# A change to a kernel

A Trainium2 kernel in Tile. Each change is traced through the code before it is run; then its result is given, and at the end why.

## The inputs

From the reference program:

~~~python
D_MODEL = 1024
BATCH = 1
SEQ = 512
DEPTH = 2
CHUNK = 64
QBLK = 128
POOL_WIDTH = D_MODEL
POOL_GROUPS = 4
POOL_GROUP = POOL_WIDTH // POOL_GROUPS
POOL_WINDOWS = (2, 4, 8, 16)
DIFF_QK_DIM = 128
DIFF_V_DIM = 2 * DIFF_QK_DIM
DIFF_HEADS = D_MODEL // DIFF_V_DIM
DIFF_QK_WIDTH = DIFF_HEADS * 2 * DIFF_QK_DIM
DIFF_V_WIDTH = DIFF_HEADS * DIFF_V_DIM
ROT_DIM = DIFF_QK_DIM // 4
ROPE_THETA = 500000.0
N_BRANCHES = 2
IN_WIDTH = POOL_WIDTH + 2 * DIFF_QK_WIDTH + DIFF_V_WIDTH + N_BRANCHES * D_MODEL
FFN_HIDDEN = -(-8 * D_MODEL // (3 * 256)) * 256
NORM_EPS = 1e-6
kernel_name = "hybrid_pool_diffattn_gated_block"
_drawn_inputs = setup_inputs
def setup_inputs(seed: int = 0) -> dict:
    key = jax.random.key(seed)
    ks = jax.random.split(key, 16)
    f32 = jnp.float32
    nrm = lambda k, shp, std: jax.random.normal(k, shp, f32) * std
    return {
        "x": jax.random.normal(ks[0], (BATCH, SEQ, D_MODEL), f32),
        "norm1_g": 1.0 + nrm(ks[1], (DEPTH, D_MODEL), 0.02),
        "w_in": nrm(ks[2], (DEPTH, D_MODEL, IN_WIDTH), D_MODEL ** -0.5),
        "q_norm_g": 1.0 + nrm(ks[3], (DEPTH, DIFF_QK_DIM), 0.02),
        "k_norm_g": 1.0 + nrm(ks[4], (DEPTH, DIFF_QK_DIM), 0.02),
        "lam_q1": nrm(ks[5], (DEPTH, DIFF_QK_DIM), 0.1),
        "lam_k1": nrm(ks[6], (DEPTH, DIFF_QK_DIM), 0.1),
        "lam_q2": nrm(ks[7], (DEPTH, DIFF_QK_DIM), 0.1),
        "lam_k2": nrm(ks[8], (DEPTH, DIFF_QK_DIM), 0.1),
        "subln_g": 1.0 + nrm(ks[9], (DEPTH, DIFF_V_DIM), 0.02),
        "pool_w": nrm(ks[10], (DEPTH, POOL_GROUPS, POOL_GROUP, POOL_GROUP), POOL_GROUP ** -0.5),
        "pool_scale": 1.0 + nrm(ks[11], (DEPTH, POOL_WIDTH), 0.02),
        "w_out": nrm(ks[12], (DEPTH, D_MODEL, D_MODEL), D_MODEL ** -0.5),
        "norm2_g": 1.0 + nrm(ks[13], (DEPTH, D_MODEL), 0.02),
        "w_ffn_in": nrm(ks[14], (DEPTH, D_MODEL, 2 * FFN_HIDDEN), D_MODEL ** -0.5),
        "w_ffn_out": nrm(ks[15], (DEPTH, FFN_HIDDEN, D_MODEL), FFN_HIDDEN ** -0.5),
    }
def setup_inputs(seed=0):
    import zlib
    import numpy as np
    out = dict(_drawn_inputs(seed))
    spreads = {}
    factors = {'q_norm_g': 6.743,
     'k_norm_g': 6.864,
     'lam_k2': 4.866,
     'subln_g': 5.255,
     'pool_scale': 4.975,
     'norm2_g': 3.154}
    for name, (base, spread) in spreads.items():
        noise = np.random.default_rng([zlib.crc32(name.encode()), seed]).standard_normal(out[name].shape)
        drawn = base * np.exp(spread * noise) if base else spread * noise
        out[name] = __import__('jax').numpy.asarray(drawn.astype(out[name].dtype))
    for name, factor in factors.items():
        out[name] = (out[name] * factor).astype(out[name].dtype)
    return out
~~~

## The kernel

This version passes the check below.

~~~python
import heapq
import math
from contextlib import ExitStack
import concourse.bass as bass
import concourse.tile as tile
from concourse import mybir
from concourse.masks import make_identity
from concourse._compat import with_exitstack
F32 = mybir.dt.float32
F32R = mybir.dt.float32r
AF = mybir.ActivationFunctionType
ALU = mybir.AluOpType
AX = mybir.AxisListType
PSUM = bass.MemoryType.PSUM
P = 128
D = 1024
S = 512
L = 2
NT = S // P
KD = D // P
QK = 128
VD = 256
CHUNK = 64
ROT = 32
HALF = ROT // 2
THETA = 500000.0
FF = 2816
EPS = 1e-6
WINDOWS = (2, 4, 8, 16)
MASKED = -3.0e38
ROUNDS = ((0, 8), (8, 16), (16, 22))
R_QG, R_LAM, R_SG = 0, 256, 768
ORDER = (3, 2, 1, 0)
HIDDEN_AT = {0: ("qk", 4), 4: ("v", 2), 6: ("u", 2), 8: ("m", 2), 10: ("qk", 4), 14: ("v", 2), 16: ("u", 2), 18: ("m", 2),
             20: ("qk", 4)}
QK_WAIT, SCORE_WAIT, PROB_WAIT, AV_WAIT, NORM_WAIT, MERGE_WAIT = 20400, 33600, 25200, 11400, 15000, 15000
def weight_plan():
    plan = []
    def block(name, layer, cols, k0=0, k1=KD):
        for k in range(k0, k1, 2):
            plan.append((name, layer, k, cols))
    def span(*parts):
        return [c for a, n in parts for c in range(a, a + n)]
    def qk(j):
        return span((1024 + 256 * j, 256), (2048 + 256 * j, 256))
    def vg(j):
        return span((3072 + 256 * j, 256), (5120 + 256 * j, 256))
    def ug(j):
        return span((256 * j, 256), (4096 + 256 * j, 256))
    for layer in range(L):
        def out(heads):
            for cb in range(2):
                for j in heads:
                    block("w_out", layer, span((512 * cb, 512)), 2 * j, 2 * j + 2)
        for i, j in enumerate(ORDER):
            block("w_in", layer, qk(j))
            if i >= 2:
                out(ORDER[i - 2:i - 1])
            block("w_in", layer, vg(j))
            if i:
                block("w_in", layer, ug(ORDER[i - 1]))
        block("w_in", layer, ug(ORDER[3]))
        out(ORDER[2:])
        def ffn_in(f):
            block("w_ffn_in", layer, span((P * f, 256), (FF + P * f, 256)))
        def ffn_out(f0, f1):
            for cb in range(2):
                block("w_ffn_out", layer, span((512 * cb, 512)), f0, f1)
        for r, (f0, f1) in enumerate(ROUNDS):
            for f in range(f0, f1, 2):
                ffn_in(f)
                if r and f == f0:
                    ffn_out(*ROUNDS[r - 1])
        ffn_out(*ROUNDS[-1])
    return plan
@with_exitstack
def trunk_kernel(
    ctx: ExitStack,
    tc: tile.TileContext,
    x: bass.AP,
    wts: bass.AP,
    pool_w: bass.AP,
    gains: bass.AP,
    rows: bass.AP,
    scales: bass.AP,
    tables: bass.AP,
    out: bass.AP,
):
    nc = tc.nc
    const = ctx.enter_context(tc.tile_pool(name="const", bufs=1))
    sb = ctx.enter_context(tc.tile_pool(name="sb", bufs=1))
    ps = ctx.enter_context(tc.tile_pool(name="ps", bufs=1, space=PSUM))
    def mm_ps():
        return ps.tile([P, 512], F32, name="mm", tag="mm", bufs=3)
    def s_ps():
        return ps.tile([P, 512], F32, name="sc", tag="sc", bufs=2)
    def tr_ps():
        return ps.tile([P, 512], F32, name="tr", tag="tr", bufs=2)
    oy = ps.tile([P, 2, VD], F32, name="oy", tag="oy")
    turns = [0]
    def o_ps():
        turns[0] += 1
        return oy[:, turns[0] % 2, :]
    res = [sb.tile([P, D], F32, name=f"res{t}", tag=f"res{t}") for t in range(NT)]
    ident = const.tile([P, P], F32, name="ident")
    mhalf = const.tile([P, 4], F32, name="mhalf")
    scale = const.tile([P, L * KD], F32, name="scale")
    tab = const.tile([P, 2 * NT * ROT + 4 * 16], F32, name="tab")
    cos_t = tab[:, :NT * ROT].rearrange("p (t r) -> p t r", t=NT)
    sin_t = tab[:, NT * ROT:2 * NT * ROT].rearrange("p (t r) -> p t r", t=NT)
    inv_t = tab[:, 2 * NT * ROT:].rearrange("p (j c) -> p j c", j=4)
    qkg = [const.tile([P, 2 * QK], F32, name=f"qkg{i}") for i in range(L)]
    sg = [const.tile([P, VD], F32, name=f"sg{i}") for i in range(L)]
    lams = [sb.tile([P, 2, 2, QK], F32, name="lv", tag="up", bufs=2) for i in range(L)]
    neglam = [const.tile([P, 1], F32, name=f"nl{i}") for i in range(L)]
    def spread(row):
        return row.partition_broadcast(P)
    def lambdas():
        for layer in range(L):
            lam_init = 0.8 - 0.6 * math.exp(-0.3 * layer)
            lv, nl = lams[layer], neglam[layer]
            lp = sb.tile([P, 2, QK], F32, name="lp", tag="qn", bufs=3)
            nc.vector.tensor_mul(lp, lv[:, :, 0, :], lv[:, :, 1, :])
            l2 = const.tile([P, 2], F32, name=f"l2{layer}")
            nc.vector.tensor_reduce(l2, lp, axis=AX.X, op=ALU.add)
            nc.scalar.activation(l2, l2, AF.Exp)
            nc.vector.tensor_sub(nl, l2[:, 1:2], l2[:, 0:1])
            nc.vector.tensor_scalar_add(nl, nl, -lam_init)
    plan = weight_plan()
    at = [0]
    def split(hi, lo, src):
        ins = nc.scalar.copy(hi, src)
        nc.vector.tensor_sub(lo, src, hi.bitcast(F32))
        return ins
    def split_half(hi, lo, src):
        nc.scalar.activation(hi, src, AF.Copy, scale=0.5)
        nc.vector.scalar_tensor_tensor(lo, src, 0.5, hi.bitcast(F32), op0=ALU.mult, op1=ALU.subtract)
    def piece(raw=None):
        i = at[0]
        at[0] += 1
        if raw is None:
            raw = sb.tile([P, 2, 512], F32, name="raw", tag="raw", bufs=3)
        nc.sync.dma_start(raw.rearrange("p a b -> p (a b)"), wts[i])
        hi = sb.tile([P, 2, 512], F32R, name="whi", tag="whi", bufs=8)
        lo = sb.tile([P, 2, 512], F32R, name="wlo", tag="wlo", bufs=8)
        split(hi, lo, raw)
        return [(hi[:, a, :], lo[:, a, :]) for a in range(2)]
    def wblock(n):
        return [pair for _ in range(n // 2) for pair in piece()]
    clock = [0]
    waiting = []
    count = [0]
    running = [False]
    def later(delay, what):
        heapq.heappush(waiting, (clock[0] + delay, count[0], what))
        count[0] += 1
    def run_due(done=None):
        if running[0]:
            return
        running[0] = True
        while waiting and (waiting[0][0] <= clock[0] if done is None else not done()):
            heapq.heappop(waiting)[2]()
        running[0] = False
        assert done is None or done()
    def product(acc, pairs):
        n = len(pairs)
        for i, ((ah, al), (bh, bl)) in enumerate(pairs):
            run_due()
            nc.tensor.matmul(acc, lhsT=ah, rhs=bh, start=i == 0, stop=False)
            nc.tensor.matmul(acc, lhsT=ah, rhs=bl, start=False, stop=False)
            nc.tensor.matmul(acc, lhsT=al, rhs=bh, start=False, stop=i == n - 1)
            clock[0] += 3 * acc.shape[-1]
    def transpose(dst, src):
        nc.tensor.transpose(dst, src, ident)
        clock[0] += 2 * P
    def rsqrt_mean(ss, n, width, times=(1.0,)):
        r = sb.tile([P, width], F32, name="r", tag="r", bufs=4)
        part = width // len(times)
        for i, f in enumerate(times):
            cs = slice(i * part, (i + 1) * part)
            nc.vector.tensor_scalar(r[:, cs], ss[:, cs], 1.0 / (n * f * f), EPS / (f * f), op0=ALU.mult, op1=ALU.add)
        nc.gpsimd.tensor_tensor(r, r, mhalf[:, :width], op=ALU.pow)
        return r
    def small(name, width=1):
        return sb.tile([P, width], F32, name=name, tag=name, bufs=4)
    ready = set()
    def need(*keys):
        run_due(lambda: all(k in ready for k in keys))
    def gain_row(i):
        g = sb.tile([P, D], F32, name="g", tag="tb")
        nc.sync.dma_start(g, spread(gains[i]))
        return [g[:, h * 512:(h + 1) * 512] for h in range(2)]
    def normed(key, t, xh, xl, g):
        xs = sb.tile([P, D], F32, name="xs", tag="mj", bufs=2)
        ss = small("ss")
        nc.scalar.activation(xs, res[t], AF.Square, accum_out=ss)
        r = rsqrt_mean(ss, D, 1)
        for half in range(2):
            cs = slice(half * 512, (half + 1) * 512)
            scaled = nc.vector.scalar_tensor_tensor(xs[:, cs], res[t][:, cs], r, g[half], op0=ALU.mult, op1=ALU.mult)
        def turn():
            for half in range(2):
                tp = tr_ps()
                for i in range(4):
                    k = half * 4 + i
                    transpose(tp[:, i * P:(i + 1) * P], xs[:, k * P:(k + 1) * P])
                tv = tp.rearrange("p (k c) -> p k c", k=4)
                ks = slice(half * 4, half * 4 + 4)
                copied = split(xh[:, ks, t * P:(t + 1) * P], xl[:, ks, t * P:(t + 1) * P], tv)
            ready.add((key, t))
            return copied
        if key == "x0" and not t:
            return scaled, turn
        later(NORM_WAIT, turn)
    def new_xT():
        xh = sb.tile([P, KD, S], F32R, name="xh", tag="xh")
        xl = sb.tile([P, KD, S], F32R, name="xl", tag="xl")
        return xh, xl
    def pair(name, tag, n):
        return [sb.tile([P, n, S], F32R, name=name + part, tag=tag, bufs=2) for part in "hl"]
    def rotate(qn, t):
        ca = cos_t[:, t, :].unsqueeze(1).broadcast_to([P, 4, ROT])
        m1 = sb.tile([P, 4, ROT], F32, name="m1", tag="m1", bufs=2)
        m2 = sb.tile([P, 4, ROT], F32, name="m2", tag="m2", bufs=2)
        nc.vector.tensor_mul(m1, qn[:, :, :ROT], ca)
        for a in range(2):
            sa = sin_t[:, t, a * HALF:(a + 1) * HALF].unsqueeze(1).broadcast_to([P, 4, HALF])
            b = (1 - a) * HALF
            nc.vector.tensor_mul(m2[:, :, a * HALF:(a + 1) * HALF], qn[:, :, b:b + HALF], sa)
        nc.vector.tensor_add(qn[:, :, :ROT], m1, m2)
    def token(t):
        return slice(t * P, (t + 1) * P)
    nc.scalar.dma_start(res[0], x[token(0), :])
    ones = const.tile([1, P], F32, name="ones")
    row = sb.tile([1, D], F32, name="row", tag="tb")
    nc.sync.dma_start(row, gains[0:1])
    make_identity(nc, ident)
    nc.gpsimd.memset(mhalf, -0.5)
    nc.vector.memset(ones, 1.0)
    g = [s_ps(), s_ps()]
    for h in range(2):
        nc.tensor.matmul(g[h], lhsT=ones, rhs=row[:, h * 512:(h + 1) * 512], start=True, stop=True)
    xh, xl = new_xT()
    scaled, turn0 = normed("x0", 0, xh, xl, g)
    raws = [sb.tile([P, 4, 512], F32, name="raw4", tag="qk", bufs=2) for _ in range(2)]
    raws = [raws[i // 2][:, i % 2 * 2:(i % 2 + 1) * 2, :] for i in range(4)]
    with tc.issue_after(scaled.ins):
        first = piece(raws[0])
    with tc.issue_after(turn0().ins):
        for i in range(1, 4):
            first += piece(raws[i])
            if i >= 2:
                nc.sync.dma_start(res[i - 1], x[token(i - 1), :])
                normed("x0", i - 1, xh, xl, g)
        nc.sync.dma_start(res[3], x[token(3), :])
        normed("x0", 3, xh, xl, g)
    nc.sync.dma_start(tab, tables)
    nc.sync.dma_start(scale, scales)
    for i in range(L):
        nc.sync.dma_start(qkg[i], spread(rows[i][R_QG:R_QG + 2 * QK]))
        nc.sync.dma_start(sg[i], spread(rows[i][R_SG:R_SG + VD]))
        nc.sync.dma_start(lams[i].rearrange("p a b c -> p (a b c)"), spread(rows[i][R_LAM:R_LAM + 4 * QK]))
    for layer in range(L):
        lam_init = 0.8 - 0.6 * math.exp(-0.3 * layer)
        def x_tok(t):
            return [(xh[:, k, token(t)], xl[:, k, token(t)]) for k in range(KD)]
        def x_all(t0=0, t1=NT):
            return [(xh[:, k, t0 * P:t1 * P], xl[:, k, t0 * P:t1 * P]) for k in range(KD)]
        def cut(pairs, c0, c1):
            return [(h[:, c0:c1], l[:, c0:c1]) for h, l in pairs]
        def attention(j, before, then):
            if before is not None:
                need(*((layer, before, "s", t) for t in range(NT)))
            qh, ql = pair("q", "qk", 4)
            mj = sb.tile([P, 2, S], F32, name="mj", tag="mj", bufs=2)
            def v_at(v, t):
                return v[:, t // 2, t % 2 * VD:(t % 2 + 1) * VD]
            def turn(t, qn):
                tp = tr_ps()
                for h in range(4):
                    transpose(tp[:, h * P:(h + 1) * P], qn[:, h, :])
                split(qh[:, :, token(t)], ql[:, :, token(t)], tp.rearrange("p (h c) -> p h c", h=4))
                later(SCORE_WAIT, lambda: scores(t))
            def scores(t):
                width = (t + 1) * P
                prob = []
                st = small("st", 2)
                mx = small("mx", 2)
                for c in range(2):
                    sc = s_ps()
                    product(sc[:, :width], [(
                        (qh[:, c, token(t)], ql[:, c, token(t)]), (qh[:, 2 + c, :width], ql[:, 2 + c, :width]))])
                    nc.vector.memset(sc[:CHUNK, width - CHUNK:width], MASKED)
                    nc.vector.tensor_reduce(mx[:, c:c + 1], sc[:, :width], axis=AX.X, op=ALU.max, negate=True)
                    pr = sb.tile([P, S], F32, name="pr", tag=f"pr{c}", bufs=2)
                    nc.scalar.activation(pr[:, :width], sc[:, :width], AF.Exp, bias=mx[:, c:c + 1], accum_out=st[:, c:c + 1])
                    prob.append(pr[:, :width])
                rc = small("rc", 2)
                nc.vector.reciprocal(rc, st)
                nc.vector.tensor_mul(rc[:, 1:2], rc[:, 1:2], neglam[layer])
                nc.vector.tensor_scalar_mul(prob[1], prob[1], rc[:, 1:2])
                nc.vector.scalar_tensor_tensor(prob[0], prob[0], rc[:, 0:1], prob[1], op0=ALU.mult, op1=ALU.add)
                later(PROB_WAIT, lambda: turn_prob(t, prob[0]))
                ready.add((layer, j, "s", t))
            def turn_prob(t, pr):
                tp = tr_ps()
                for k in range(t + 1):
                    transpose(tp[:, token(k)], pr[:, token(k)])
                ah = sb.tile([P, S], F32R, name="ah", tag="ah")
                al = sb.tile([P, S], F32R, name="al", tag="al")
                width = (t + 1) * P
                split(ah[:, :width], al[:, :width], tp[:, :width])
                later(AV_WAIT, lambda: weighted(t, ah, al))
            def weighted(t, ah, al):
                if (layer, j, "v", t) not in ready:
                    later(2400, lambda: weighted(t, ah, al))
                    return
                o = o_ps()
                product(o, [((ah[:, token(k)], al[:, token(k)]), (v_at(vh, k), v_at(vl, k))) for k in range(t + 1)])
                ss = small("sso")
                m = sb.tile([P, VD], F32, name="mt", tag="mt", bufs=3)
                nc.scalar.activation(m, o, AF.Square, accum_out=ss)
                r = rsqrt_mean(ss, VD, 1, (1.0 - lam_init,))
                nc.vector.scalar_tensor_tensor(m, o, r, sg[layer], op0=ALU.mult, op1=ALU.mult)
                nc.vector.scalar_tensor_tensor(m, tb[:, t, :], 1.0, m, op0=ALU.add, op1=ALU.mult)
                ready.add((layer, j, "o", t))
                later(MERGE_WAIT, lambda: turn_out(t, m))
            def turn_out(t, m):
                tp = tr_ps()
                for a in range(2):
                    transpose(tp[:, a * P:(a + 1) * P], m[:, a * P:(a + 1) * P])
                nc.scalar.copy(mj[:, :, token(t)], tp[:, :VD].rearrange("p (a c) -> p a c", a=2))
                ready.add((layer, j, "mj", t))
            w = wblock(KD) if layer or j != ORDER[0] else first
            for t in range(NT):
                need((f"x{layer}", t))
                acc = mm_ps()
                product(acc, list(zip(x_tok(t), w)))
                qn = sb.tile([P, 4, QK], F32, name="qn", tag="qn", bufs=3)
                ss = small("ss4", 4)
                for h in range(4):
                    nc.scalar.activation(qn[:, h, :], acc[:, h * QK:(h + 1) * QK], AF.Square, accum_out=ss[:, h:h + 1])
                r = rsqrt_mean(ss, QK, 4, (QK ** -0.5, 1.0))
                for h in range(4):
                    g = qkg[layer][:, h // 2 * QK:(h // 2 + 1) * QK]
                    nc.vector.scalar_tensor_tensor(
                        qn[:, h, :], acc[:, h * QK:(h + 1) * QK], r[:, h:h + 1], g, op0=ALU.mult, op1=ALU.mult)
                rotate(qn, t)
                later(QK_WAIT, lambda t=t, qn=qn: turn(t, qn))
                if not t and then is not None:
                    then()
            if before is not None:
                need(*((layer, before, "o", t) for t in range(NT)))
            vh, vl = pair("v", "v", 2)
            tb = sb.tile([P, NT, VD], F32, name="tb", tag="tb")
            w = wblock(KD)
            if not layer and j == ORDER[0]:
                lambdas()
            for t in range(NT):
                acc = mm_ps()
                product(acc, list(zip(x_tok(t), w)))
                split(v_at(vh, t), v_at(vl, t), acc[:, :VD])
                nc.scalar.activation(tb[:, t, :], acc[:, VD:], AF.Tanh, scale=0.5)
                ready.add((layer, j, "v", t))
            return mj
        def pool_weights(j):
            raw = sb.tile([P, 2, VD], F32, name="pwr", tag="raw", bufs=3)
            nc.scalar.dma_start(raw.rearrange("p a b -> p (a b)"), pool_w[layer, j])
            hi = sb.tile([P, 2, VD], F32R, name="pwh", tag="pwh")
            lo = sb.tile([P, 2, VD], F32R, name="pwl", tag="pwl")
            split(hi, lo, raw)
            return [(hi[:, a, :], lo[:, a, :]) for a in range(2)]
        def windowed(j, c, acc, uh, ul):
            window = WINDOWS[j]
            up = sb.tile([P, 16 + S], F32, name="up", tag="up", bufs=2)
            nc.vector.memset(up[:, :16], 0.0)
            nc.scalar.copy(up[:, 16:], acc)
            prev, step, n = up, 1, 0
            while step < window:
                cur = sb.tile([P, 16 + S], F32, name="us", tag=f"us{n % 2}")
                nc.vector.memset(cur[:, :16], 0.0)
                nc.vector.tensor_add(cur[:, 16:], prev[:, 16:], prev[:, 16 - step:16 + S - step])
                prev, step, n = cur, step * 2, n + 1
            head = sb.tile([P, 16], F32, name="head", tag="head", bufs=2)
            nc.vector.tensor_mul(head, prev[:, 16:32], inv_t[:, j, :])
            nc.vector.scalar_tensor_tensor(
                prev[:, 32:], prev[:, 32:], 1.0 / window, up[:, 32:], op0=ALU.mult, op1=ALU.subtract)
            nc.vector.tensor_sub(prev[:, 16:32], head, up[:, 16:32])
            split(uh[:, c, :], ul[:, c, :], prev[:, 16:])
        def merged(j, mj, mh, ml):
            w = wblock(KD)
            pw = pool_weights(j)
            uh, ul = pair("u", "u", 2)
            for c in range(2):
                acc = mm_ps()
                product(acc, list(zip(cut(w, c * P, (c + 1) * P), x_all())))
                windowed(j, c, acc, uh, ul)
            gates = []
            for c in range(2):
                acc = mm_ps()
                product(acc, list(zip(cut(w, VD + c * P, VD + (c + 1) * P), x_all())))
                ta = sb.tile([P, S], F32, name="ta", tag="ta", bufs=2)
                nc.scalar.activation(ta, acc, AF.Tanh, scale=0.5)
                gates.append(ta)
            need(*((layer, j, "mj", t) for t in range(NT)))
            for c in range(2):
                y = mm_ps()
                product(y, list(zip(cut(pw, c * P, (c + 1) * P), [(uh[:, a, :], ul[:, a, :]) for a in range(2)])))
                ta = gates[c]
                k = KD * layer + 2 * j + c
                nc.vector.scalar_tensor_tensor(ta, ta, 1.0, y, op0=ALU.add, op1=ALU.mult)
                nc.vector.scalar_tensor_tensor(ta, ta, scale[:, k:k + 1], mj[:, c, :], op0=ALU.mult, op1=ALU.add)
                split_half(mh[:, c, :], ml[:, c, :], ta)
        def add_out(pairs, t, cb, parts=1, store=False):
            n = 512 // parts
            for i in range(parts):
                here = mm_ps()[:, :n]
                product(here, [(a, (b[0][:, i * n:(i + 1) * n], b[1][:, i * n:(i + 1) * n])) for a, b in pairs])
                cs = slice(cb * 512 + i * n, cb * 512 + (i + 1) * n)
                nc.vector.tensor_add(res[t][:, cs], here, res[t][:, cs])
                if store:
                    nc.sync.dma_start(out[token(t), cs], res[t][:, cs])
        def project_out(heads, last):
            nonlocal xh, xl
            w = [wblock(2 * len(heads)) for cb in range(2)]
            if last:
                xh, xl = new_xT()
                g = gain_row(2 * layer + 1)
            for t in range(NT):
                for cb in range(2):
                    add_out([((ms[j][0][:, a, token(t)], ms[j][1][:, a, token(t)]), w[cb][2 * i + a])
                             for i, j in enumerate(heads) for a in range(2)], t, cb)
                if last:
                    normed(f"h{layer}", t, xh, xl, g)
        ms, mjs = {}, {}
        def mix(i):
            j = ORDER[i]
            if i == 2:
                need(*((layer, ORDER[3], "s", t) for t in range(NT)))
                ms[j] = pair("m", "qk", 4)
            else:
                ms[j] = pair("m", "m", 2)
            merged(j, mjs[j], *ms[j])
        for i, j in enumerate(ORDER):
            then = (lambda: project_out(ORDER[i - 2:i - 1], False)) if i >= 2 else None
            mjs[j] = attention(j, ORDER[i - 1] if i else None, then)
            if i:
                mix(i - 1)
        mix(3)
        project_out(ORDER[2:], True)
        hidden = {}
        def swiglu(f, gate, up):
            th = sb.tile([P, S], F32, name="th", tag=f"pr{f % 2}", bufs=2)
            nc.scalar.activation(th, gate, AF.Tanh, scale=0.5)
            nc.vector.scalar_tensor_tensor(th, th, 1.0, gate, op0=ALU.add, op1=ALU.mult)
            n = S // 2 if f == ROUNDS[-1][1] - 1 else S
            for c in range(0, S, n):
                cs = slice(c, c + n)
                nc.vector.scalar_tensor_tensor(th[:, cs], th[:, cs], 0.5, up[:, cs], op0=ALU.mult, op1=ALU.mult)
                split(hidden[f][0][:, cs], hidden[f][1][:, cs], th[:, cs])
        def ffn_in(f0):
            w = wblock(KD)
            if f0 in HIDDEN_AT:
                tag, n = HIDDEN_AT[f0]
                hh, hl = pair("f", tag, n)
                for i in range(n):
                    hidden[f0 + i] = (hh[:, i, :], hl[:, i, :])
            if f0 == 0:
                accs = [mm_ps(), mm_ps(), s_ps(), s_ps()]
                for h in range(2):
                    need(*((f"h{layer}", t) for t in range(2 * h, 2 * h + 2)))
                    for i in range(4):
                        c = (i % 2) * 2 + i // 2
                        product(accs[i][:, h * VD:(h + 1) * VD],
                                list(zip(cut(w, c * P, (c + 1) * P), x_all(2 * h, 2 * h + 2))))
                for i in range(2):
                    swiglu(i, accs[2 * i], accs[2 * i + 1])
                return
            for i in range(2):
                gate, up = mm_ps(), mm_ps()
                for acc, c in ((gate, i), (up, 2 + i)):
                    product(acc, list(zip(cut(w, c * P, (c + 1) * P), x_all())))
                swiglu(f0 + i, gate, up)
        def ffn_out(f0, f1, last):
            nonlocal xh, xl
            for cb in range(2):
                w = wblock(f1 - f0)
                if last and cb and layer + 1 < L:
                    xh, xl = new_xT()
                    g = gain_row(2 * layer + 2)
                for t in range(NT):
                    end = last and layer == L - 1
                    add_out([((hidden[f][0][:, token(t)], hidden[f][1][:, token(t)]), w[f - f0]) for f in range(f0, f1)],
                            t, cb, 2 if end and cb and t == NT - 1 else 1, end)
                    if last and cb and not end:
                        normed(f"x{layer + 1}", t, xh, xl, g)
        for r, (f0, f1) in enumerate(ROUNDS):
            for f in range(f0, f1, 2):
                ffn_in(f)
                if r and f == f0:
                    ffn_out(*ROUNDS[r - 1], False)
        ffn_out(*ROUNDS[-1], True)
    assert at[0] == len(plan) and not waiting
def constants():
    import numpy as np
    f = np.float32
    pos = np.arange(S, dtype=f)
    inv_freq = np.power(f(THETA), -np.arange(0, ROT, 2, dtype=f) / f(ROT)).astype(f)
    ang = pos[:, None] * inv_freq[None, :]
    cos, sin = np.cos(ang).astype(f), np.sin(ang).astype(f)
    def by_token(a):
        return a.reshape(NT, P, ROT).transpose(1, 0, 2).reshape(P, NT * ROT)
    a = by_token(np.concatenate([cos, cos], 1))
    b = by_token(np.concatenate([-sin, sin], 1))
    c = np.stack([f(1) / np.minimum(np.arange(16, dtype=f) + f(1), f(w)) for w in WINDOWS])
    c = np.broadcast_to(c.reshape(1, -1), (P, 64))
    return np.ascontiguousarray(np.concatenate([a, b, c], 1).astype(f))
def kernel(**inputs):
    import numpy as np
    import concourse.bacc as bacc
    from concourse.bass_utils import run_bass_kernel_spmd
    given = {k: np.asarray(v) for k, v in inputs.items()}
    plan = weight_plan()
    wts = np.empty((len(plan), P, 2, 512), np.float32)
    for i, (name, layer, k, cols) in enumerate(plan):
        part = given[name][layer][k * P:(k + 2) * P, cols]
        wts[i] = part.reshape(2, P, 512).transpose(1, 0, 2)
    pool_w = given["pool_w"].reshape(L, 4, 2, P, VD).transpose(0, 1, 3, 2, 4)
    gains = np.stack([given["norm1_g"], given["norm2_g"]], 1).reshape(L * 2, D)
    rows = np.concatenate(
        [given[n] for n in ("q_norm_g", "k_norm_g", "lam_q1", "lam_k1", "lam_q2", "lam_k2", "subln_g")], 1)
    arrays = {
        "in_x": given["x"].reshape(S, D),
        "in_wts": wts.reshape(len(plan), P, 1024),
        "in_pool_w": pool_w.reshape(L, 4, P, 2 * VD),
        "in_gains": gains,
        "in_rows": rows,
        "in_scales": given["pool_scale"].reshape(L * KD, P).T,
        "in_tables": constants(),
    }
    arrays = {k: np.ascontiguousarray(v) for k, v in arrays.items()}
    nc = bacc.Bacc("TRN2", target_bir_lowering=False, num_devices=1, dynamic_dma_scratch_size=1024)
    args = [nc.dram_tensor(k, v.shape, mybir.dt.from_np(v.dtype), kind="ExternalInput").ap() for k, v in arrays.items()]
    args.append(nc.dram_tensor("out_0", (S, D), F32, kind="ExternalOutput").ap())
    with tile.TileContext(nc) as tc:
        trunk_kernel(tc, *args)
    r = run_bass_kernel_spmd(nc, [arrays], core_ids=[0])
    return r.results[0]["out_0"].reshape(1, S, D)
~~~

## The check

Each version is built for the chip and then run in the instruction-level simulator with its race detector on. The run must end, and the outputs must be finite and agree with the reference within bounds. A version can fail by a data race, a semaphore race, a deadlock, NaN or inf, wrong values, a read of memory that it has not written, or a refusal by the build. The simulator fills memory that was never written with NaN and refuses most reads of bytes that still belong to an earlier tile. Tile gives a tile its slot at its first write; tiles of one tag take their slots in the order in which the code first writes them, while other ready work may be reordered; a deadlock over slots is found when the kernel is built.

## Change 1, to the kernel above

~~~diff
--- before.py
+++ after.py
@@ -28,17 +28,17 @@
 EPS = 1e-6
 WINDOWS = (2, 4, 8, 16)
 MASKED = -3.0e38
+RAWS, SPLITS = 7, 6
 ROUNDS = ((0, 8), (8, 16), (16, 22))
 R_QG, R_LAM, R_SG = 0, 256, 768
 ORDER = (3, 2, 1, 0)
-HIDDEN_AT = {0: ("qk", 4), 4: ("v", 2), 6: ("u", 2), 8: ("m", 2), 10: ("qk", 4), 14: ("v", 2), 16: ("u", 2), 18: ("m", 2),
-             20: ("qk", 4)}
+HIDDEN_AT = {0: "u", 2: "m", 4: "pr", 6: "us", 8: "mj", 10: "u", 12: "m", 14: "pr", 16: "us", 18: "u", 20: "m"}
 QK_WAIT, SCORE_WAIT, PROB_WAIT, AV_WAIT, NORM_WAIT, MERGE_WAIT = 20400, 33600, 25200, 11400, 15000, 15000
 def weight_plan():
     plan = []
     def block(name, layer, cols, k0=0, k1=KD):
         for k in range(k0, k1, 2):
-            plan.append((name, layer, k, cols))
+            plan.append((name, layer, k, 2, cols))
     def span(*parts):
         return [c for a, n in parts for c in range(a, a + n)]
     def qk(j):
@@ -62,7 +62,9 @@
         block("w_in", layer, ug(ORDER[3]))
         out(ORDER[2:])
         def ffn_in(f):
-            block("w_ffn_in", layer, span((P * f, 256), (FF + P * f, 256)))
+            gate, up = span((P * f, 256)), span((FF + P * f, 256))
+            for k, cols in ((0, gate), (0, up), (4, up), (4, gate)):
+                plan.append(("w_ffn_in", layer, k, 4, cols))
         def ffn_out(f0, f1):
             for cb in range(2):
                 block("w_ffn_out", layer, span((512 * cb, 512)), f0, f1)
@@ -139,12 +141,28 @@
         i = at[0]
         at[0] += 1
         if raw is None:
-            raw = sb.tile([P, 2, 512], F32, name="raw", tag="raw", bufs=3)
+            raw = sb.tile([P, 2, 512], F32, name="raw", tag="raw", bufs=RAWS)
         nc.sync.dma_start(raw.rearrange("p a b -> p (a b)"), wts[i])
-        hi = sb.tile([P, 2, 512], F32R, name="whi", tag="whi", bufs=8)
-        lo = sb.tile([P, 2, 512], F32R, name="wlo", tag="wlo", bufs=8)
+        hi = sb.tile([P, 2, 512], F32R, name="whi", tag="whi", bufs=SPLITS)
+        lo = sb.tile([P, 2, 512], F32R, name="wlo", tag="wlo", bufs=SPLITS)
         split(hi, lo, raw)
         return [(hi[:, a, :], lo[:, a, :]) for a in range(2)]
+    def loaded():
+        i = at[0]
+        at[0] += 1
+        raw = sb.tile([P, 4, VD], F32, name="raw", tag="raw", bufs=RAWS)
+        nc.sync.dma_start(raw.rearrange("p a b -> p (a b)"), wts[i])
+        return i, raw
+    def parts(src, piece_no=None):
+        hi = sb.tile([P, 4, VD], F32R, name="whi", tag="whi", bufs=SPLITS)
+        lo = sb.tile([P, 4, VD], F32R, name="wlo", tag="wlo", bufs=SPLITS)
+        if piece_no is None:
+            split(hi, lo, src)
+        else:
+            nc.scalar.copy(hi, src)
+            nc.scalar.activation(lo, src, AF.Copy, scale=-1.0)
+            nc.gpsimd.dma_start(lo.rearrange("p a b -> p (a b)"), wts[piece_no], accum_op=ALU.add)
+        return hi, lo
     def wblock(n):
         return [pair for _ in range(n // 2) for pair in piece()]
     clock = [0]
@@ -170,6 +188,17 @@
             nc.tensor.matmul(acc, lhsT=ah, rhs=bl, start=False, stop=False)
             nc.tensor.matmul(acc, lhsT=al, rhs=bh, start=False, stop=i == n - 1)
             clock[0] += 3 * acc.shape[-1]
+    def pair_product(acc, a, b, start):
+        for i in range(2):
+            for k in range(4):
+                run_due()
+                ah, al = (x[:, k, i * P:(i + 1) * P] for x in a)
+                bh, bl = (x[:, k, :] for x in b)
+                nc.tensor.matmul(acc[:, i, :], lhsT=ah, rhs=bh, start=start and not i and not k, stop=False,
+                                 skip_group_check=True)
+                nc.tensor.matmul(acc[:, i, :], lhsT=ah, rhs=bl, start=False, stop=False, skip_group_check=True)
+                nc.tensor.matmul(acc[:, i, :], lhsT=al, rhs=bh, start=False, stop=i == 1 and k == 3, skip_group_check=True)
+                clock[0] += 3 * acc.shape[-1]
     def transpose(dst, src):
         nc.tensor.transpose(dst, src, ident)
         clock[0] += 2 * P
@@ -187,10 +216,11 @@
     def need(*keys):
         run_due(lambda: all(k in ready for k in keys))
     def gain_row(i):
-        g = sb.tile([P, D], F32, name="g", tag="tb")
-        nc.sync.dma_start(g, spread(gains[i]))
-        return [g[:, h * 512:(h + 1) * 512] for h in range(2)]
-    def normed(key, t, xh, xl, g):
+        g = [sb.tile([P, 512], F32, name="g", tag="tb", bufs=2) for _ in range(2)]
+        for h in range(2):
+            nc.sync.dma_start(g[h], spread(gains[i][h * 512:(h + 1) * 512]))
+        return g
+    def normed(key, t, xh, xl, g, into=None):
         xs = sb.tile([P, D], F32, name="xs", tag="mj", bufs=2)
         ss = small("ss")
         nc.scalar.activation(xs, res[t], AF.Square, accum_out=ss)
@@ -199,19 +229,59 @@
             cs = slice(half * 512, (half + 1) * 512)
             scaled = nc.vector.scalar_tensor_tensor(xs[:, cs], res[t][:, cs], r, g[half], op0=ALU.mult, op1=ALU.mult)
         def turn():
+            tvs = []
             for half in range(2):
                 tp = tr_ps()
                 for i in range(4):
                     k = half * 4 + i
                     transpose(tp[:, i * P:(i + 1) * P], xs[:, k * P:(k + 1) * P])
                 tv = tp.rearrange("p (k c) -> p k c", k=4)
-                ks = slice(half * 4, half * 4 + 4)
-                copied = split(xh[:, ks, t * P:(t + 1) * P], xl[:, ks, t * P:(t + 1) * P], tv)
+                tvs.append(tv)
+                if into is None:
+                    ks = slice(half * 4, half * 4 + 4)
+                    copied = split(xh[:, ks, t * P:(t + 1) * P], xl[:, ks, t * P:(t + 1) * P], tv)
+            if into is not None:
+                copied = into(t, tvs)
             ready.add((key, t))
             return copied
         if key == "x0" and not t:
             return scaled, turn
         later(NORM_WAIT, turn)
+    class Quarters:
+        def __init__(self):
+            four = [sb.tile([P, 4, 4, VD], F32R, name="xq" + p, tag="x" + p) for p in "hl"]
+            two = [sb.tile([P, 2, 4, VD], F32R, name="xr" + p, tag="qk", bufs=2) for p in "hl"]
+            one = [sb.tile([P, 4, VD], F32R, name="xt" + p, tag="v", bufs=2) for p in "hl"]
+            self.b11, self.b21, self.b22, self.t1 = ([x[:, i] for x in four] for i in range(4))
+            self.t2, self.t3 = ([x[:, i] for x in two] for i in range(2))
+            self.t4 = one
+            self.raw = {}
+        def put(self, t, tvs):
+            cs = slice(t % 2 * P, (t % 2 + 1) * P)
+            def out(to, src):
+                return split(to[0][:, :, cs], to[1][:, :, cs], src)
+            if t < 2:
+                for half, to in ((0, self.b11), (1, self.b21)):
+                    raw = sb.tile([P, 4, P], F32, name="xw", tag=f"pr{half}", bufs=2)
+                    nc.scalar.copy(raw, tvs[half])
+                    self.raw[t, half] = raw
+                    last = out(to, raw)
+                return last
+            r11, r21 = self.raw[t - 2, 0], self.raw[t - 2, 1]
+            def temp(tag, bufs):
+                return sb.tile([P, 4, P], F32, name="xd", tag=tag, bufs=bufs)
+            t1, t2, t3, t4 = temp("qn", 3), temp("qn", 3), temp("ta", 2), temp("ta", 2)
+            nc.vector.tensor_sub(t1, tvs[0], r11)
+            nc.vector.tensor_sub(t2, tvs[1], t1)
+            out(self.t2, t2)
+            out(self.t1, t1)
+            b22 = temp("qn", 3)
+            nc.scalar.copy(b22, tvs[1])
+            nc.vector.tensor_sub(t3, b22, tvs[0])
+            out(self.b22, b22)
+            out(self.t3, t3)
+            nc.vector.tensor_sub(t4, r21, t2)
+            return out(self.t4, t4)
     def new_xT():
         xh = sb.tile([P, KD, S], F32R, name="xh", tag="xh")
         xl = sb.tile([P, KD, S], F32R, name="xl", tag="xl")
@@ -232,7 +302,7 @@
         return slice(t * P, (t + 1) * P)
     nc.scalar.dma_start(res[0], x[token(0), :])
     ones = const.tile([1, P], F32, name="ones")
-    row = sb.tile([1, D], F32, name="row", tag="tb")
+    row = sb.tile([1, D], F32, name="row", tag="raw", bufs=RAWS)
     nc.sync.dma_start(row, gains[0:1])
     make_identity(nc, ident)
     nc.gpsimd.memset(mhalf, -0.5)
@@ -322,7 +392,7 @@
                 nc.scalar.activation(m, o, AF.Square, accum_out=ss)
                 r = rsqrt_mean(ss, VD, 1, (1.0 - lam_init,))
                 nc.vector.scalar_tensor_tensor(m, o, r, sg[layer], op0=ALU.mult, op1=ALU.mult)
-                nc.vector.scalar_tensor_tensor(m, tb[:, t, :], 1.0, m, op0=ALU.add, op1=ALU.mult)
+                nc.vector.scalar_tensor_tensor(m, tb[t // 2][:, t % 2, :], 1.0, m, op0=ALU.add, op1=ALU.mult)
                 ready.add((layer, j, "o", t))
                 later(MERGE_WAIT, lambda: turn_out(t, m))
             def turn_out(t, m):
@@ -352,7 +422,7 @@
             if before is not None:
                 need(*((layer, before, "o", t) for t in range(NT)))
             vh, vl = pair("v", "v", 2)
-            tb = sb.tile([P, NT, VD], F32, name="tb", tag="tb")
+            tb = [sb.tile([P, 2, VD], F32, name="tb", tag="tb", bufs=2) for _ in range(2)]
             w = wblock(KD)
             if not layer and j == ORDER[0]:
                 lambdas()
@@ -360,11 +430,11 @@
                 acc = mm_ps()
                 product(acc, list(zip(x_tok(t), w)))
                 split(v_at(vh, t), v_at(vl, t), acc[:, :VD])
-                nc.scalar.activation(tb[:, t, :], acc[:, VD:], AF.Tanh, scale=0.5)
+                nc.scalar.activation(tb[t // 2][:, t % 2, :], acc[:, VD:], AF.Tanh, scale=0.5)
                 ready.add((layer, j, "v", t))
             return mj
         def pool_weights(j):
-            raw = sb.tile([P, 2, VD], F32, name="pwr", tag="raw", bufs=3)
+            raw = sb.tile([P, 2, VD], F32, name="pwr", tag="raw", bufs=RAWS)
             nc.scalar.dma_start(raw.rearrange("p a b -> p (a b)"), pool_w[layer, j])
             hi = sb.tile([P, 2, VD], F32R, name="pwh", tag="pwh")
             lo = sb.tile([P, 2, VD], F32R, name="pwl", tag="pwl")
@@ -377,7 +447,7 @@
             nc.scalar.copy(up[:, 16:], acc)
             prev, step, n = up, 1, 0
             while step < window:
-                cur = sb.tile([P, 16 + S], F32, name="us", tag=f"us{n % 2}")
+                cur = sb.tile([P, 16 + S], F32, name="us", tag="us", bufs=2)
                 nc.vector.memset(cur[:, :16], 0.0)
                 nc.vector.tensor_add(cur[:, 16:], prev[:, 16:], prev[:, 16 - step:16 + S - step])
                 prev, step, n = cur, step * 2, n + 1
@@ -420,18 +490,18 @@
                 nc.vector.tensor_add(res[t][:, cs], here, res[t][:, cs])
                 if store:
                     nc.sync.dma_start(out[token(t), cs], res[t][:, cs])
+        quarters = []
         def project_out(heads, last):
-            nonlocal xh, xl
             w = [wblock(2 * len(heads)) for cb in range(2)]
             if last:
-                xh, xl = new_xT()
+                quarters.append(Quarters())
                 g = gain_row(2 * layer + 1)
             for t in range(NT):
                 for cb in range(2):
                     add_out([((ms[j][0][:, a, token(t)], ms[j][1][:, a, token(t)]), w[cb][2 * i + a])
                              for i, j in enumerate(heads) for a in range(2)], t, cb)
                 if last:
-                    normed(f"h{layer}", t, xh, xl, g)
+                    normed(f"h{layer}", t, None, None, g, quarters[-1].put)
         ms, mjs = {}, {}
         def mix(i):
             j = ORDER[i]
@@ -449,38 +519,99 @@
         mix(3)
         project_out(ORDER[2:], True)
         hidden = {}
-        def swiglu(f, gate, up):
-            th = sb.tile([P, S], F32, name="th", tag=f"pr{f % 2}", bufs=2)
+        def swiglu(to, h, gate, up):
+            th = sb.tile([P, 2, VD], F32, name="th", tag="tb", bufs=2)
             nc.scalar.activation(th, gate, AF.Tanh, scale=0.5)
             nc.vector.scalar_tensor_tensor(th, th, 1.0, gate, op0=ALU.add, op1=ALU.mult)
-            n = S // 2 if f == ROUNDS[-1][1] - 1 else S
-            for c in range(0, S, n):
-                cs = slice(c, c + n)
-                nc.vector.scalar_tensor_tensor(th[:, cs], th[:, cs], 0.5, up[:, cs], op0=ALU.mult, op1=ALU.mult)
-                split(hidden[f][0][:, cs], hidden[f][1][:, cs], th[:, cs])
+            nc.vector.scalar_tensor_tensor(th, th, 0.5, up, op0=ALU.mult, op1=ALU.mult)
+            cs = slice(h * VD, (h + 1) * VD)
+            for i in range(2):
+                split(to[i][0][:, cs], to[i][1][:, cs], th[:, i, :])
+        def hidden_pair(f0):
+            tag = HIDDEN_AT[f0]
+            if tag in ("u", "m", "mj"):
+                hh, hl = (sb.tile([P, 2, S], F32R, name="f" + part, tag=tag, bufs=2) for part in "hl")
+                return [(hh[:, i, :], hl[:, i, :]) for i in range(2)]
+            tags = (("pr0", 2), ("pr1", 2)) if tag == "pr" else (("up", 2), ("us", 2))
+            out = []
+            for tg, bufs in tags:
+                out.append([sb.tile([P, S], F32R, name="f" + part, tag=tg, bufs=bufs) for part in "hl"])
+            return out
+        class Ffn:
+            def __init__(self, f0):
+                q = quarters[-1]
+                n11, r11 = loaded()
+                _, r21 = loaded()
+                n22, r22 = loaded()
+                n12, r12 = loaded()
+                self.f0 = f0
+                s1 = sb.tile([P, 4, VD], F32, name="ws", tag="raw", bufs=RAWS)
+                a11 = parts(r11, n11)
+                nc.vector.tensor_add(s1, r21, r22)
+                nc.vector.tensor_sub(r21, r11, r21)
+                nc.vector.tensor_sub(r11, s1, r11)
+                s2 = parts(r11)
+                s1 = parts(s1)
+                a12 = parts(r12, n12)
+                nc.vector.tensor_sub(r12, r12, r11)
+                s3 = parts(r21)
+                s4 = parts(r12)
+                a22 = parts(r22, n22)
+                self.pairs = {1: (a11, q.b11), 2: (a12, q.b21), 3: (s4, q.b22), 4: (a22, q.t4), 5: (s1, q.t1), 6: (s2, q.t2),
+                              7: (s3, q.t3)}
+                self.to = hidden_pair(f0)
+                for i in range(2):
+                    hidden[f0 + i] = self.to[i]
+            def temp(self, tag, bufs=1):
+                return sb.tile([P, 2, VD], F32, name="c" + tag, tag=tag, bufs=bufs)
+            def p(self, n, acc, start=True):
+                pair_product(acc, *self.pairs[n], start)
+            def first(self):
+                self.a = s_ps().rearrange("p (i c) -> p i c", i=2)
+                self.p(1, self.a)
+                self.x1 = self.temp("qn", 3)
+                nc.scalar.copy(self.x1, self.a)
+            def second(self):
+                self.p(2, self.a, False)
+            def rest(self, second=False):
+                b, c = (mm_ps().rearrange("p (i c) -> p i c", i=2) for _ in range(2))
+                self.p(6, b)
+                x2 = self.temp("qn", 3)
+                nc.vector.tensor_add(x2, b, self.x1)
+                self.p(5, c)
+                p5 = self.temp("ah")
+                nc.scalar.copy(p5, c)
+                if second:
+                    self.second()
+                self.p(7, b, False)
+                x3 = self.temp("ta", 2)
+                nc.vector.tensor_add(x3, b, self.x1)
+                self.p(3, c, False)
+                c22 = self.temp("pwl")
+                nc.vector.tensor_add(c22, x3, p5)
+                c12 = self.temp("al")
+                nc.vector.tensor_add(c12, c, x2)
+                swiglu(self.to, 1, c12, c22)
+                d = tr_ps().rearrange("p (i c) -> p i c", i=2)
+                self.p(4, d)
+                c21 = self.temp("pwh")
+                nc.vector.tensor_add(c21, d, x3)
+                swiglu(self.to, 0, self.a, c21)
         def ffn_in(f0):
-            w = wblock(KD)
-            if f0 in HIDDEN_AT:
-                tag, n = HIDDEN_AT[f0]
-                hh, hl = pair("f", tag, n)
-                for i in range(n):
-                    hidden[f0 + i] = (hh[:, i, :], hl[:, i, :])
             if f0 == 0:
-                accs = [mm_ps(), mm_ps(), s_ps(), s_ps()]
-                for h in range(2):
-                    need(*((f"h{layer}", t) for t in range(2 * h, 2 * h + 2)))
-                    for i in range(4):
-                        c = (i % 2) * 2 + i // 2
-                        product(accs[i][:, h * VD:(h + 1) * VD],
-                                list(zip(cut(w, c * P, (c + 1) * P), x_all(2 * h, 2 * h + 2))))
-                for i in range(2):
-                    swiglu(i, accs[2 * i], accs[2 * i + 1])
-                return
-            for i in range(2):
-                gate, up = mm_ps(), mm_ps()
-                for acc, c in ((gate, i), (up, 2 + i)):
-                    product(acc, list(zip(cut(w, c * P, (c + 1) * P), x_all())))
-                swiglu(f0 + i, gate, up)
+                firsts = [Ffn(0), Ffn(2)]
+                need(*((f"h{layer}", t) for t in range(2)))
+                for x in firsts:
+                    x.first()
+                for x in firsts:
+                    x.second()
+                need(*((f"h{layer}", t) for t in range(2, 4)))
+                for x in firsts:
+                    x.rest()
+            elif f0 > 2:
+                x = Ffn(f0)
+                x.first()
+                x.rest(True)
         def ffn_out(f0, f1, last):
             nonlocal xh, xl
             for cb in range(2):
@@ -522,9 +653,9 @@
     given = {k: np.asarray(v) for k, v in inputs.items()}
     plan = weight_plan()
     wts = np.empty((len(plan), P, 2, 512), np.float32)
-    for i, (name, layer, k, cols) in enumerate(plan):
-        part = given[name][layer][k * P:(k + 2) * P, cols]
-        wts[i] = part.reshape(2, P, 512).transpose(1, 0, 2)
+    for i, (name, layer, k, n, cols) in enumerate(plan):
+        part = given[name][layer][k * P:(k + n) * P, cols]
+        wts[i] = part.reshape(n, P, len(cols)).transpose(1, 0, 2).reshape(P, 2, 512)
     pool_w = given["pool_w"].reshape(L, 4, 2, P, VD).transpose(0, 1, 3, 2, 4)
     gains = np.stack([given["norm1_g"], given["norm2_g"]], 1).reshape(L * 2, D)
     rows = np.concatenate(
~~~

### Trace

1. Hunks in order.
- Constants: `RAWS, SPLITS = 7, 6`; `HIDDEN_AT` now maps every even f to a tag. Plan entries gain a row-block count, and w_ffn_in becomes four [4 x 128, 256] pieces.
- `piece`: raw 3→7 slots, whi and wlo 8→6 each. New are `loaded`, and `parts` with an accumulating DMA.
- `pair_product`: two column halves in one PSUM bank.
- `gain_row`, `tb`: one 4 KiB tile becomes two 2 KiB tiles.
- `normed(..., into)` and `Quarters`: tags xh, xl, qk, v, pr0/pr1, qn, ta.
- `row` moves to tag raw; us0/us1 become us with 2 slots.
- `project_out`, `swiglu`, `hidden_pair`, `Ffn`, `ffn_in`: tags raw, whi, wlo, qn, ah, al, ta, pwl, pwh, tb, and for the hidden tiles u, m, mj, pr0/pr1, up, us; PSUM mm, sc, tr.
- Host packing uses n.

2. Packing: `part.reshape(n, P, len(cols))` with n=4 and 256 columns gives 4x256=1024 per partition, matching `raw` [P,4,256]. With n=2 and 512 columns it is as before. Plan order is (0,gate),(0,up),(4,up),(4,gate), matching n11, r21, n22, n12. Closed.

3. Is the algebra right? S1=A21+A22. `tensor_sub(r21, r11, r21)` gives S3=A11-A21, then `r11 = s1 - r11` gives S2, and `r12 = r12 - r11` gives S4, after a12 was split. On the x side, t1=B12-B11, t2=B22-t1, t3=B22-B12, t4=B21-t2. Then x2=P6+P1, x3=P6+P7+P1, c22=x3+P5, c12=P5+P3+x2, c21=P4+x3 (t4 carries the sign), and a=P1+P2. These are the four Winograd results. Closed.

4. `parts` with a piece number: hi is rounded w, and lo is first rounded -w, that is -hi. The DMA adds w, leaving w-hi. It is issued from gpsimd, where the Trainium skill's DMA page places accumulate and cast. That the sum is formed before rounding to F32R is not stated there; this stays a small doubt.

5. PSUM: `acc` is [P,2,256] fp32, 2 KiB, one bank. Only i=0,k=0 has start, which clears the bits of the whole bank, so the i=1 half's first matmul overwrites. The Trainium skill's PSUM page gives this idiom for disjoint columns. `self.p(7, b, False)` adds onto P6 after x2 has read it, and the bits are still set. Each VectorE op has at most one PSUM input: `tensor_add(x2, b, self.x1)`, `tensor_sub(t3, b22, tvs[0])`, and swiglu with `self.a` in PSUM but c21 in SBUF. Closed.

6. Space: raw +16 KiB, whi and wlo -16 KiB together, tb unchanged. The other new tiles are no larger than their tags' slots ([P,4,4,256] is 16 KiB in xh, as [P,8,512] was). Growth is nil.

7. Tag qk: `xr` needs both slots while ms[1], a qk pair, is read by `project_out`. The order comes from the clock. With C0 at normed(0), each token costs two add_outs of 4x3x512=6144, so 12288. turn(0), due at C0+15000, adds 8x256=2048. normed(2) falls at 26624; turn(1), due at 27288, adds 2048 during token 3; normed(3) falls at 40960. turn(2) is due at 41624, after the last read of ms[1] is traced. xr is therefore written after those reads in code order, and no cycle follows. Earlier deferred work is gone, since `merged` needed every mj of the last head.

8. Tag whi: Ffn(0) and Ffn(2) write 14 tiles over 6 slots before `first`. The seventh, a22 of Ffn(0), can take a11's slot after P1. The eighth, a11 of Ffn(2), needs a12 of Ffn(0) released by P2 of Ffn(0), which the code places after P1 of Ffn(2). P2 of Ffn(0) depends only on its own operands and bank, so the scheduler may run it earlier as ready work. This is not by itself a proven cycle.

9. Tag qn has 3 slots. Who holds them around the first FFN pair?
`self.x1 = self.temp("qn", 3)` in `first` is written by `nc.scalar.copy(self.x1, self.a)` and last read by `tensor_add(x3, b, self.x1)` in `rest`. `put` for t>=2 takes t1, t2 and b22, all `temp("qn", 3)`.

Code order for f0=0: first(0), first(2), second(0), second(2), need(h2,h3), rest(0), rest(2). Let N=40960 be the clock at normed(3). `need` for h0 and h1 pops nothing, as both turns have run. One `pair_product` is 8x3x256=6144. In P1 of Ffn(0), turn(2) comes due at N+664 and adds 2048. Its t1, t2, b22 are all released by its own splits and subtractions before any x1 is needed, so it is harmless.

x1 of Ffn(0) is traced at N+8192. P1 of Ffn(2) ends at N+14336, and x1 of Ffn(2) is traced there. turn(3) is due at N+15000; the last `run_due` in that P1 is at N+13568, so turn(3) is not yet due. It fires in second(0), at the check at N+15104.

10. At turn(3), `put(3, ...)` does `tensor_sub(t1, tvs[0], r11)` and then `tensor_sub(t2, tvs[1], t1)`. First writes on qn in code order are x1(0), x1(2), t1, t2. x1(0) takes one slot, x1(2) the second, t1 the third. t2 needs a fourth.
- t1 cannot be released before the t2 subtraction that reads it, nor before `out(self.t1, t1)`.
- x1(0) and x1(2) are released only by x2 and x3 in `rest`. x2 needs P6=S2·T2 over all 256 columns, and `q.t2`'s columns 128:256 are written by `out(self.t2, t2)` in this very turn.

So t2 waits for x1 or t1, and each of those waits for t2.

11. Could reordering escape it? Tiles of one tag are first written in code order, so t2 cannot precede x1(2). Tile reordering other ready work cannot supply a slot. Even if turn(3) were left to `need(h2,h3)`, both x1 tiles would still be held. Only a turn(3) traced before x1(2) would avoid it, and step 9 puts it 768 clock units after.

12. Remaining places. `hidden_pair` for "us" uses tags up and us, 2 slots each, whose pool use is over. HIDDEN_AT reuses u at 10 after 0 and 18 after 10, and ffn_out of the earlier round is traced after `ffn_in(8)` and `ffn_in(16)`, before the reuse. `c` tags ah, al, pwl, pwh hold 2 KiB each and are consumed within one `rest`. Nothing earlier fails with certainty.

13. Weighing: the qn cycle is met on every schedule, in layer 0, and slot deadlocks are found when the kernel is built, before any values are compared. The rounding doubt of step 4 would come only later. The forecast is a deadlock over slots of tag qn.

Verdict before the run: it deadlocks (chance of passing: 7 in 100).

### Result

The version deadlocked.

~~~text
DeadlockException: Deadlock detected!
Tile raw_4206 (needed by I-4207, InstDMACopy from kernel.py::154) is waiting for a slot of tag 'raw' (without tag= or offset=, a tile's tag is its name) of pool 'sb' (bufs=7); all of that tag's slots are held by raw_3692, raw_3694, raw_3696, raw_3698, raw_4202, raw_4204, ws_3700.
Tile whi_3713 (needed by I-3715, InstTensorCopy from kernel.py::134) is waiting for a slot of tag 'whi' (without tag= or offset=, a tile's tag is its name) of pool 'sb' (bufs=6); all of that tag's slots are held by whi_3663, whi_3667, whi_3677, whi_3681, whi_3685, whi_3709.
Tile xd_3836 (needed by I-3840, InstTensorTensor from kernel.py::275) is waiting for a slot of tag 'qn' of pool 'sb' (bufs=3); all of that tag's slots are held by cqn_3793, cqn_3820, xd_3835.
If the tiles on a line above must be live at the same time, raise bufs= for their tag or give some of them another tag.
  line 676, in kernel: with tile.TileContext(nc) as tc:
~~~

## Trying a fix

Step 10 found it: `cqn_3793` and `cqn_3820` are the two `x1`, `xd_3835` is `t1`, and `xd_3836` is `t2`. The `whi_3713` and `raw_4206` lines follow from the stalled P6. Two non-`qn` slots for `t1`, `t2` leave one for `b22`.

~~~diff
--- before.py
+++ after.py
@@ -271,5 +271,5 @@
             def temp(tag, bufs):
                 return sb.tile([P, 4, P], F32, name="xd", tag=tag, bufs=bufs)
-            t1, t2, t3, t4 = temp("qn", 3), temp("qn", 3), temp("ta", 2), temp("ta", 2)
+            t1, t2, t3, t4 = temp("up", 2), temp("up", 2), temp("ta", 2), temp("ta", 2)
             nc.vector.tensor_sub(t1, tvs[0], r11)
             nc.vector.tensor_sub(t2, tvs[1], t1)
~~~

Both `up` slots are idle after `windowed` until the hidden tiles of f=6, and 2048 bytes fit their 2112, so space does not grow. Tag `qn` then holds two `x1` and one of `b22` or `x2`. P6 can run and free `whi`, then `raw`. What remains is the risk of faults never reached: the accumulating DMA into F32R with its small scratch, or rounding in the seven-product sums. Chance of passing: 77 in 100.

The patched version passed the check.

The run confirms that moving `t1` and `t2` out of `qn` ends the deadlock, and that the `whi` and `raw` stalls went with it; the patched version was not run on a chip. The patch cures the fault for the check and keeps both `x1` tiles and the whole change. It gives up only idle `up` slots, which now carry `Quarters` temporaries.

## Why change 1 failed

The rule is the one given under "The check": a tile gets its slot at its first write, and tiles of one tag are first written in code order. So a temporary of a deferred turn must wait when earlier tiles of its tag hold all of that tag's slots. Before the change, `turn` read `xs` and wrote `xh` and `xl` but took no SBUF temporary, and the branch for `f0 == 0` kept its partial sums in PSUM, so no wait over `qn` could join them.

On a chip. The build stops while the instructions are being ordered, so no program exists and nothing reaches a chip.

The trace in hindsight. Steps 9 to 11 decided it. The recounts hold: x1 of Ffn(2) at N+14336, the turn at N+15104, 768 later.

Step 8 stopped at the eighth whi tile and left its doubt open. By the spacing of the ids in the message, the a12 of Ffn(0) was already released, so its P2 did run early, as that step allowed; the stall came at the tenth tile, s1 of Ffn(2). The patched version leaves whi, wlo and raw as they were and builds, so those tags hold no cycle of their own.

The deadlock did not settle the rounding doubt of step 4, but the patched version keeps the same accumulating DMA and meets the bounds in the simulator.

To carry over. When a change holds a temporary across deferred work that borrows the same tag, list that tag's first writes in code order, with the clock of each deferred call, and check that, wherever all slots are held, some held tile can be released without the waiting one.
